# A change to a kernel

A Trainium2 kernel in raw Bass. Each change is traced through the code before it is run; then its result is given, and at the end why.

## The inputs

From the reference program:

~~~python
D_MODEL = 1024
BATCH = 1
SEQ = 1024
DEPTH = 2
DEC_BATCH = 8
DEC_SEQ = 8
PAST_LEN = 8192
PAGE_SIZE = 128
N_MIXERS = 2
N_RET_LAYERS = (DEPTH + 1) // 2
N_SSM_LAYERS = DEPTH // 2
RET_HEADS = 4
RET_DK = D_MODEL // RET_HEADS
RET_DV = 2 * RET_DK
RET_VW = RET_HEADS * RET_DV
RET_IN = 2 * RET_HEADS * RET_DK + 2 * RET_VW
SSM_DINNER = 2 * D_MODEL
SSM_HEADDIM = 64
SSM_HEADS = SSM_DINNER // SSM_HEADDIM
SSM_GROUPS = 8
SSM_DSTATE = 128
SSM_CONV = 4
SSM_CONVDIM = SSM_DINNER + 2 * SSM_GROUPS * SSM_DSTATE
SSM_IN = 2 * SSM_DINNER + 2 * SSM_GROUPS * SSM_DSTATE + SSM_HEADS
CHUNK = 128
ROPE_BASE = 10000.0
EPS = 1e-6
kernel_name = "retnet_mamba2_interleaved_decode_step"
_drawn_inputs = setup_inputs
def setup_inputs(seed: int = 0) -> dict:
    key = jax.random.key(seed)
    ks = jax.random.split(key, 24)
    nr, ns = N_RET_LAYERS, N_SSM_LAYERS
    f32 = jnp.float32
    dt0 = jnp.exp(jax.random.uniform(ks[17], (ns, SSM_HEADS), f32) * (math.log(0.1) - math.log(0.001)) + math.log(0.001))
    return {
        "x_prompt": jax.random.normal(ks[0], (BATCH, SEQ, D_MODEL), f32),
        "x_sample": jax.random.normal(ks[1], (DEC_BATCH, DEC_SEQ, D_MODEL), f32),
        "state_ret": 0.1 * jax.random.normal(ks[2], (nr, DEC_BATCH, RET_HEADS, RET_DK, RET_DV), f32),
        "state_ssm": 0.1 * jax.random.normal(ks[3], (ns, DEC_BATCH, SSM_HEADS, SSM_DSTATE, SSM_HEADDIM), f32),
        "state_conv": jax.random.normal(ks[4], (ns, DEC_BATCH, SSM_CONV - 1, SSM_CONVDIM), f32),
        "ret_norm": 1.0 + 0.02 * jax.random.normal(ks[5], (nr, D_MODEL), f32),
        "ret_w_in": jax.random.normal(ks[6], (nr, D_MODEL, RET_IN), f32) * D_MODEL ** -0.5,
        "ret_head_norm": 1.0 + 0.02 * jax.random.normal(ks[7], (nr, RET_VW), f32),
        "ret_w_out": jax.random.normal(ks[8], (nr, RET_VW, D_MODEL), f32) * RET_VW ** -0.5,
        "ssm_norm": 1.0 + 0.02 * jax.random.normal(ks[9], (ns, D_MODEL), f32),
        "ssm_w_in": jax.random.normal(ks[10], (ns, D_MODEL, SSM_IN), f32) * D_MODEL ** -0.5,
        "ssm_conv_w": jax.random.normal(ks[11], (ns, SSM_CONV, SSM_CONVDIM), f32) * SSM_CONV ** -0.5,
        "ssm_conv_b": 0.01 * jax.random.normal(ks[12], (ns, SSM_CONVDIM), f32),
        "ssm_dt_bias": dt0 + jnp.log(-jnp.expm1(-dt0)),
        "ssm_a_log": jnp.log(jax.random.uniform(ks[13], (ns, SSM_HEADS), f32, 1.0, 16.0)),
        "ssm_d": 1.0 + 0.02 * jax.random.normal(ks[14], (ns, SSM_HEADS), f32),
        "ssm_gate_norm": 1.0 + 0.02 * jax.random.normal(ks[15], (ns, SSM_DINNER), f32),
        "ssm_w_out": jax.random.normal(ks[16], (ns, SSM_DINNER, D_MODEL), f32) * SSM_DINNER ** -0.5,
        "final_norm": 1.0 + 0.02 * jax.random.normal(ks[18], (D_MODEL,), f32),
    }
def setup_inputs(seed=0):
    import zlib
    import numpy as np
    out = dict(_drawn_inputs(seed))
    spreads = {}
    factors = {'ret_head_norm': 3.385,
     'ssm_conv_b': 3.686,
     'ssm_d': 7.986,
     'ssm_gate_norm': 4.233,
     'final_norm': 2.895}
    for name, (base, spread) in spreads.items():
        noise = np.random.default_rng([zlib.crc32(name.encode()), seed]).standard_normal(out[name].shape)
        drawn = base * np.exp(spread * noise) if base else spread * noise
        out[name] = __import__('jax').numpy.asarray(drawn.astype(out[name].dtype))
    for name, factor in factors.items():
        out[name] = (out[name] * factor).astype(out[name].dtype)
    return out
~~~

## The kernel

This version passes the check below. Parts that the changes do not touch are left out, as marked.

~~~python
import numpy as np
import concourse.bass as bass
from concourse import mybir
from contextlib import ExitStack
F32 = mybir.dt.float32
F32R = mybir.dt.float32r
ALU = mybir.AluOpType
ACT = mybir.ActivationFunctionType
P = 128
D = 1024
SEQ = 1024
DB, DS = 8, 8
NS = DB * DS
T = SEQ + NS
KD = D // P
BLK = 4
TB = T // BLK
BANK = 512
NCH = SEQ // P
RH, RDK, RDV = 4, 256, 512
RIN = 2 * RH * RDK + 2 * RH * RDV
INNER = 2 * D
KI = INNER // P
SG, SHG, SDS, SHD = 8, 4, 128, 64
# ... lines 25 to 32 left out
CROWS = TAP + 1 + DB * (TAP - 1)
B = 8
def shape_constants():
# ... lines 36 to 46 left out
    rdec = np.zeros((RH, P, P + NS))
    rdec[:, :, :P] = decay
    rdec[:, :NS, P:] = decay_s / gam[:, None, None] ** (t % DS + 1)[None, None, :]
    rq = np.broadcast_to(gam[:, None, None] ** (i[None, None, :] + 1), (RH, P, P))
    rcol = np.zeros((RH, P, 5))
    rcol[:, :, 0] = gam[:, None] ** (P - 1 - i)[None, :] * scale
    rcol[:, :, 1] = gam[:, None] ** (DS - 1 - i % DS)[None, :] * scale
    rcol[:, :, 2] = (gam ** P)[:, None]
    rcol[:, :, 3] = (gam ** DS)[:, None]
    rcol[:, :, 4] = gam[:, None] ** (i % DS + 1)[None, :]
    far = -1e30
    f = np.float32
    return {
        "ident": np.eye(P, dtype=f),
        "ones": np.ones((P, P), f),
        "cos": np.cos(ang.astype(f)).astype(f),
        "sin": np.sin(ang.astype(f)).astype(f),
        "rdec": rdec.astype(f), "rq": np.ascontiguousarray(rq).astype(f),
        "rcol": rcol.astype(f),
        "seqcol_twice": (i[:, None] % NS // DS == np.arange(DB)[None, :]).astype(f),
        "seqcol": (t[:, None] // DS == np.arange(DB)[None, :]).astype(f),
        "least": np.where(i[:, None] <= i[None, :], -far, far).astype(f),
        "least_s": np.where(same & (t[:, None] <= t[None, :]), -far, far).astype(f),
        "upto": (i[:, None] <= i[None, :]).astype(f),
        "upto_s": (same & (t[:, None] <= t[None, :])).astype(f),
        "same_s": same.astype(f),
    }
def dma_wait(eng, sem, n):
    eng.wait_ge(sem, 16 * n)
# ... lines 76 to 82 stand in the diff
    NT, NH = len(TILES), len(TILES) // 2
    XB, TP = 3, 3
    ORDER = (0, 1, 2, 3, 4, 5, 6)
    ORDER_1 = (0, 2, 5, 3, 1, 4, 6)
    A11, S2, A12, S3, S1, A22, S4 = range(7)
    A21 = S4
    B11, T2, B21, T3, T1, T4, B22 = range(7)
    SPLIT = (B11, B21, B22, T3, T1, T2, T4)
    ADDED = {T1: 1, T3: 2, T2: 3, T4: 4}
    SLOT, SLOT_1 = (0, 1, 2, 3, 0, 1, 2), (0, 0, 2, 1, 2, 3, 1)
    kinds = ["copy"] * (INNER // P // 2) + ["rope"] * (RH * RDK // P) + ["gate"] * (INNER // P // 2)
    ROPE = kinds.index("rope")
    COLS = {"copy": 2 * RH * RDK // P, "rope": -2 * ROPE, "gate": 0}
    w_v = A["ret_w_in"][0, :, :].rearrange("(k p) n -> p k n", p=P)
    sample = A["x_sample"].rearrange("b s d -> (b s) d")
    with ExitStack() as ctx:
        xh = sb(ctx, "x1hi", [P, 7, KH, HT], F32R)
        with ExitStack() as c:
# ... lines 101 to 106 left out
        ident = sb(ctx, "x1ident", [P, P], F32)
# ... lines 108 to 127 left out
        x_in = [sem(f"x1_in{t}") for t in range(NT)]
        (ident_in, gain_in, eps_in, squared, log, root, normed, turned, x_raw, x_hi, x22, s1_raw, s3_raw, s2_raw, s4_raw, s_hi,
         xa, xs1, xs3, xs2, xs4, s4_hi) = (sem("x1_" + n) for n in (
             "ident_in", "gain_in", "eps_in", "squared", "log", "root", "normed", "turned", "raw", "hi", "22", "s1_raw", "s3_raw",
             "s2_raw", "s4_raw", "s_hi", "a", "s1", "s3", "s2", "s4", "s4_hi"))
        units, taken, raw_first = sem("y1_units"), sem("y1_taken"), sem("x1_raw_first")
        raw_in, raw_done, added, w_high, w_low, tables_in = (
            sem("w1_" + n) for n in ("raw_in", "raw_done", "added", "high", "low", "tables_in"))
        mm, s1_done, c11, u2_done, u3_done, u4_done, c22, c21, c12, crossed, roped, tanhed, gated = (
            sem("y1_" + n) for n in ("mm", "s1", "c11", "u2", "u3", "u4", "c22", "c21", "c12", "crossed", "roped", "tanhed", "gated"))
        stored = [sem("y1_stored0"), sem("y1_stored1")]
# ... lines 139 to 163 left out
        with nc.Block() as block:
            @block.sync
            def _(sp):
# ... lines 167 to 179 left out
                def store(u, v, s, kind):
                    for j in range(2):
# ... lines 182 to 186 left out
                        if kind == "gate":
                            sp.wait_ge(gated, 4 * u - 4 * kinds.index("gate") + 3 + j)
                        if kind == "rope":
                            chunks, rows = (x[bass.ds(u - ROPE, 1), ..., j, :] for x in qk_out)
                        else:
                            at = (0 if kind == "copy" else 4) + 2 * s + j
                            chunks, rows = (x[bass.ds(v - kinds.index(kind) // 2, 1), ..., at, :] for x in vg_out)
                        sp.dma_start(chunks.rearrange("o c p t -> p (o c) t"),
                                     C[s][:, j, 0:SEQ].rearrange("p (c t) -> p c t", t=P)).then_inc(stored[s], 16)
# ... lines 196 to 201 stand in the diff
                        sp.wait_ge(raw_done, u + 2)
                        load_raw(u + 2, kinds[u + 2] if isinstance(v, int) else kind)
                sp.dma_start(ident[:, :], A["ident"]).then_inc(ident_in, 16)
                load_x(0)
                sp.dma_start(gB[:, :], A["ret_norm"][0, :].unsqueeze(0).to_broadcast([P, D])).then_inc(gain_in, 16)
                load_x(1)
                load_x(2)
                load_raw(0, kinds[0])
                for t in range(XB, NT):
                    load_x(t)
                sp.wait_ge(raw_done, 1)
                load_raw(1, kinds[1])
                sp.wait_ge(s1_raw, 2)
                sp.dma_start(cos[:, :], A["cos"]).then_inc(tables_in, 16)
# ... lines 216 to 223 stand in the diff
                    for k in range(KH):
                        for j, (w, x) in enumerate(((wh, xh), (wh, xl), (wl, xh))):
                            last = nc.tensor.matmul(bank[:, 2 * at + i, 0:HB], w[s][:, idx, k, :],
                                                    x[:, idx, k, i * HB:(i + 1) * HB],
                                                    start=(k == 0 and j == 0), stop=(k == KH - 1 and j == 2))
                    if i == 1:
                        last.then_inc(mm, 1)
                def weights(u, idx):
                    pe.wait_ge(w_low, 7 * u + SPLIT.index(idx) + 1)
                def turn(t):
# ... lines 234 to 237 left out
                    for k in range(KD):
                        last = nc.tensor.transpose(turn_ps[t % TP][:, k * w:(k + 1) * w], xin[0:w, t % XB, k * P:(k + 1) * P],
                                                   ident[0:w, 0:w])
# ... lines 241 to 255 left out
                def first_pair():
# ... lines 257 to 273 left out
                    pe.sem_inc(mm, 7)
# ... lines 275 to 321 left out
            def _(act):
                def high(u, s, idxs):
                    for idx in idxs:
                        if idx in ADDED:
                            act.wait_ge(added, 4 * u + ADDED[idx])
                            src = wr[s][:, idx, :, :]
                        else:
                            act.wait_ge(raw_in, 32 * u + 32)
                            src = raw[:, 1 if idx == B22 else 0, slice(0, KH) if idx == B11 else slice(KH, KD), :]
                        nc.scalar.activation(wh[s][:, idx, :, :], src, ACT.Copy).then_inc(w_high, 1)
# ... lines 332 to 336 left out
                def roots(t):
# ... lines 338 to 340 left out
                    nc.scalar.activation(junk[0:w, 0:D], xin[0:w, t % XB, :], ACT.Square, accum_out=m).then_inc(squared, 1)
                    act.wait_ge(squared, t + 1)
                    nc.scalar.activation(m, m, ACT.Ln, bias=eps[0:w, 0:1], scale=1.0 / D).then_inc(log, 1)
# ... lines 344 to 359 left out
                def save_first(u):
                    act.wait_ge(mm, 7 * u + 1)
# ... lines 362 to 368 left out
                def pair(v, s, kind, prev, first, last):
# ... lines 370 to 381 left out
                    if not last:
                        act.wait_ge(mm, 7 * u)
# ... lines 384 to 417 left out
            def _(pool):
                pool.wait_ge(s2_raw, NT - NH)
                pool.wait_ge(mm, 7)
# ... lines 421 to 428 left out
            def _(dve):
# ... lines 430 to 439 left out
                def low(u, s, idxs):
                    for idx in idxs:
                        dve.wait_ge(w_high, 7 * u + SPLIT.index(idx) + 1)
# ... lines 443 to 446 left out
                        src = wr[s][:, idx, :, :] if idx in ADDED else \
                            raw[:, 1 if idx == B22 else 0, slice(0, KH) if idx == B11 else slice(KH, KD), :]
                        nc.vector.tensor_tensor(wl[s][:, idx, :, :], src, wh[s][:, idx, :, :], ALU.subtract).then_inc(w_low, 1)
                        if idx == B22:
                            dve.wait_ge(w_low, 7 * u + SPLIT.index(idx) + 1)
                            dve.sem_inc(raw_done, 1)
# ... lines 453 to 457 left out
                def low_first():
# ... lines 459 to 463 left out
                    dve.sem_inc(raw_done, 1)
# ... lines 465 to 483 left out
                def low_sum(idx, i, done, n):
                    v = block(idx, i)
                    dve.wait_ge(s_hi, n)
                    nc.vector.tensor_tensor(xl[v], xr[v], xh[v], ALU.subtract).then_inc(done, 1)
                def ready(u, at, v=None, s=None):
                    dve.wait_ge(mm, 7 * u + at)
                    if v is not None and (not isinstance(v, int) or v):
                        dve.wait_ge(stored[s], 64 * v)
# ... lines 492 to 539 left out
                def gate(u, s, n, tile, half):
                    dve.wait_ge(tanhed, 4 * u - 4 * kinds.index("gate") + n + 1)
# ... lines 542 to 606 left out
                dve.sem_inc(added, 4)
# ... lines 608 to 612 left out
                low_sum(S3, 1, xs3, 2)
                dve.wait_ge(s1_raw, 2)
                for i in range(2):
                    dve.wait_ge(s4_raw, i + 1)
                    low_sum(S2, i, xs2, 3 + i)
                dve.wait_ge(taken, 8)
                for done in (s1_done, c11, u2_done, u3_done, u4_done, c22, c21, c12):
# ... lines 620 to 641 stand in the diff
        vhi, vlo = sb(ctx, "r_vhi", [P, RDV], F32R), sb(ctx, "r_vlo", [P, RDV], F32R)
        qd = sb(ctx, "r_qd", [P, 2, NK, P], F32)
        step = 2 * NS + NS // DB
# ... lines 645 to 662 stand in the diff
        cr_ps = ps(ctx, "r_cr", [P, RDV])
# ... lines 664 to 676 stand in the diff
        def wait(eng, s, n):
            if n > 0:
                eng.wait_ge(s, n)
        def chunk_turn(t):
            h, c = divmod(t, NCH)
            return 9 * h + (c if c < 2 else c + 1)
        def samples_turn(h):
            return 9 * h + 2
        def chunk_y(t):
            h, c = divmod(t, NCH)
            return t if h == 0 else 9 * h + c - (c == 0)
        def samples_y(h):
            return 9 * h + 9 - (h == RH - 1)
        def loaded(eng, t):
            dma_wait(eng, chunk_in[t % SL], 3 * (t // SL + 1))
        def spread(at):
            first = slice(at, at + (DB - 1) * step)
            return (qm[:, :, first].rearrange("p k (b t) -> p k b t", t=step)[:, :, :, 0:OWN],
                    qm[:, :, (DB - 1) * step + at:(DB - 1) * step + at + OWN])
# ... lines 696 to 699 left out
        with nc.Block() as block:
            @block.sync
            def _(sp):
                def load_samples(h):
                    wait(sp, v_ev, samples_turn(h - 1) + 1)
                    wait(sp, k_ev, samples_turn(h - 1) + 1)
                    wait(sp, sc_ev, samples_turn(h - 1) + 1)
                    wait(sp, q_own, h)
                    for dst, src in ((qs[:, :, :], qk_in[1][h]), (kks[:, :, 0, :], qk_in[1][RH + h]),
                                     (kks[:, :, 1, :], qk_in[1][RH + h]), (vvs[:, :, 0, :], vg_in[1][h][:, 0:NV, :]),
                                     (vvs[:, :, 1, :], vg_in[1][h][:, 0:NV, :])):
                        sp.dma_start(dst, src).then_inc(samples_in, 16)
                def load_gates(h):
                    if h:
# ... lines 714 to 725 stand in the diff
                def store_gated(t):
                    h, c = divmod(t, NCH)
                    sp.wait_ge(gated, chunk_y(t) + 1)
                    sp.dma_start(g_dram[0][c][:, h * NV:(h + 1) * NV, :], gn[:, t % 2, :, :]).then_inc(g_out[t % 2], 16)
                def store_samples(h):
                    sp.wait_ge(gated, samples_y(h) + 1)
                    sp.dma_start(g_dram[1][:, h * NV:(h + 1) * NV, :], gns[:, :, :]).then_inc(g_out[2], 16)
                def store_sums(t):
                    h, c = divmod(t, NCH)
                    sp.wait_ge(ss_ev, chunk_y(t) + 1)
                    sp.dma_start(ss_dram[h:h + 1, c * P:(c + 1) * P], ssr[:, t % 2, :]).then_inc(ss_out[t % 2], 16)
# ... lines 737 to 756 stand in the diff
                    h, c = divmod(t, NCH)
                    if t >= 2:
                        load_state(t)
                    if c == 1 and h:
                        store_sums(t - 1)
                        store_samples(h - 1)
                        load_gates(h)
                    if t + SL < STEPS:
                        load_chunk(t + SL)
                    if h == RH - 1:
                        if c == 0:
                            weights.load_gain(sp)
                        for k in range(2 * c, 2 * c + 2):
                            weights.load(sp, k)
# ... lines 771 to 775 left out
                    if c == 2 and h + 1 < RH:
                        load_samples(h + 1)
                store_sums(STEPS - 1)
                store_samples(RH - 1)
                store_sample_sums(RH - 1)
# ... lines 781 to 785 left out
            def _(pe):
                dma_wait(pe, early, 3)
                def turn(n, sums, kT_in, vT_in):
                    wait(pe, v_ev, n)
                    for k in range(NV):
                        last = nc.tensor.transpose(v_ps[:, k * P:(k + 1) * P], vT_in(k), ident[:, :])
                    last.then_inc(v_t, 1)
                    wait(pe, k_ev, n)
                    wait(pe, sc_ev, n)
# ... lines 795 to 797 left out
                    last.then_inc(k_t, 1)
# ... lines 799 to 801 left out
                def turn_samples(h, sums):
                    dma_wait(pe, samples_in, 5 * (h + 1))
                    turn(samples_turn(h), sums, lambda k: kks[:, k, :, :].rearrange("p a t -> p (a t)"),
                         lambda k: vvs[:, k, :, :].rearrange("p a t -> p (a t)"))
                def scores(n, sums, qT_in, kT_in, r):
                    pe.wait_ge(k_ev, n + 1)
                    wait(pe, sc_ev, n)
# ... lines 809 to 812 left out
                    last.then_inc(sc_mm, 1)
                def chunk_scores(t, sums):
                    scores(chunk_turn(t), sums, qk[:, t % SL, 0:NK, :], qk[:, t % SL, NK:2 * NK, :], P)
                def squares(m, r, turned, scored):
                    pe.wait_ge(k_ev, turned)
                    pe.wait_ge(sc_ev, scored)
                    pe.wait_ge(sq_sum, m + 1)
                    wait(pe, ss_ev, m)
                    nc.tensor.matmul(ss_ps[:, 0:r], ones[:, :], sq[:, 0, 0:r], start=True, stop=True).then_inc(ss_mm, 1)
                def sample(x):
                    h, c = divmod(x, NCH)
                    pe.wait_ge(s_low, x + 1)
                    if c == 0:
                        pe.wait_ge(q_own, h + 1)
# ... lines 827 to 832 left out
                    if c == 0:
                        pe.wait_ge(sc_ev, samples_turn(h) + 1)
                        pe.wait_ge(v_ev, samples_turn(h) + 1)
# ... lines 836 to 850 left out
                def states(t):
                    n = chunk_turn(t)
                    pe.wait_ge(k_ev, n + 1)
                    pe.wait_ge(v_ev, n + 1)
# ... lines 855 to 859 left out
                def chunk_rows(t):
                    h, c = divmod(t, NCH)
                    pe.wait_ge(sc_ev, chunk_turn(t) + 1)
                    wait(pe, gated, chunk_y(t))
                    if c:
                        pe.wait_ge(q_dec, 7 * h + c)
# ... lines 866 to 875 left out
                dma_wait(pe, consts, 3)
                pe.wait_ge(zeroed, 2)
                pe.wait_ge(paired, 1)
# ... lines 879 to 910 left out
            def _(act):
                dma_wait(act, early, 3)
                def prepare(t):
                    h, n = t // NCH, chunk_turn(t)
                    if t >= 2:
                        act.wait_ge(y_mm, chunk_y(t - 2) + 1)
                    act.wait_ge(v_t, n + 1)
                    nc.scalar.activation(v[:, t % 2, :], v_ps[:, :], ACT.Copy).then_inc(v_ev, 1)
                    act.wait_ge(k_t, n + 1)
                    nc.scalar.activation(kt[:, t % 2, :], k_ps[:, :], ACT.Copy, scale=rcol[:, h, 0:1]).then_inc(k_ev, 1)
                def samples_by_tokens(h):
                    n = samples_turn(h)
                    act.wait_ge(v_t, n + 1)
                    nc.scalar.activation(vs, v_ps[0:NS, :], ACT.Copy)
                    nc.scalar.activation(vhi[:, :], v_ps[:, :], ACT.Copy).then_inc(v_ev, 1)
                    act.wait_ge(k_t, n + 1)
                    nc.scalar.activation(ktf, k_ps[NS:P, :], ACT.Copy, scale=rcol[NS:P, h, 1:2])
                    nc.scalar.activation(kts[:, :], k_ps[:, :], ACT.Copy, scale=rcol[:, h, 1:2]).then_inc(k_ev, 1)
                def queries_high(h):
                    dma_wait(act, samples_in, 5 * (h + 1))
                    wait(act, cr_mm, NCH * h)
                    for hi, src in zip(spread(0), by_sequence()):
                        last = nc.scalar.activation(hi, src, ACT.Copy)
                    last.then_inc(q_hi, 1)
                def state_high(x):
                    dma_wait(act, state_in[x % 2], x // 2 + 1)
                    wait(act, cr_mm, x)
                    nc.scalar.activation(s_hi, s_in[:, x % 2, :, :], ACT.Copy).then_inc(s_high, 1)
                def own(x):
                    act.wait_ge(halves, 2 * (x // NCH + 1))
                    wait(act, sb_mm, x - 1)
                    nc.scalar.activation(ktm[:, x % 2, :], kts[:, :], ACT.Copy,
                                         scale=seqcol[:, x % NCH:x % NCH + 1]).then_inc(k_own, 1)
                def square(m, r):
                    act.wait_ge(y_mm, m + 1)
                    wait(act, ss_mm, m)
                    nc.scalar.activation(sq[:, :, 0:r], y_ps[:, :, 0:r], ACT.Square).then_inc(squared, 1)
                def take_sums(t):
                    act.wait_ge(ss_mm, chunk_y(t) + 1)
                    if t >= 2:
                        dma_wait(act, ss_out[t % 2], t // 2)
                    nc.scalar.activation(ssr[:, t % 2, :], ss_ps[0:1, :], ACT.Copy).then_inc(ss_ev, 1)
                def take_sample_sums(h):
                    act.wait_ge(ss_mm, samples_y(h) + 1)
                    if h:
                        dma_wait(act, ss_out[2], h)
                    nc.scalar.activation(ssr[:, 2, 0:NS], ss_ps[0:1, 0:NS], ACT.Copy).then_inc(ss_ev, 1)
                def take_cross(h):
# ... lines 959 to 961 left out
                    nc.scalar.activation(crs[:, :], cr_ps[:, :], ACT.Copy, scale=rcol[:, h, 4:5]).then_inc(cr_ev, 1)
                def store_sample(x):
                    act.wait_ge(sb_add, x + 1)
                    act.dma_start(head_rows(O["ret_sample"][:, x % NCH], x // NCH), s_out[:, x % 2, :, :]).then_inc(state_out[x % 2], 16)
                def store_state(h):
                    act.wait_ge(st_add, NCH * (h + 1))
                    act.dma_start(head_rows(O["ret_prompt"][:, 0], h), S[:, :, :]).then_inc(S_out, 16)
                prepare(0)
                dma_wait(act, consts, 3)
                act.wait_ge(zeroed, 2)
                for t in range(STEPS):
                    h, c = divmod(t, NCH)
# ... lines 974 to 1015 left out
                dma_wait(act, S_out, RH)
            @block.gpsimd
            def _(pool):
                dma_wait(pool, consts, 3)
# ... lines 1020 to 1025 left out
                def prepare(t):
                    h, c = divmod(t, NCH)
                    if c:
                        loaded(pool, t)
                        if t >= 2:
                            pool.wait_ge(y_mm, chunk_y(t - 2) + 1)
                        nc.gpsimd.tensor_tensor(qd[:, t % 2, :, :], qk[:, t % SL, 0:NK, :],
                                                rq[:, h:h + 1, :].to_broadcast([P, NK, P]), ALU.mult).then_inc(q_dec, 1)
                def queries_low(h):
                    pool.wait_ge(q_hi, h + 1)
                    for lo, hi, src in zip(spread(NS), spread(0), by_sequence()):
                        last = nc.gpsimd.tensor_tensor(lo, src, hi, ALU.subtract)
                    last.then_inc(q_own, 1)
                nc.gpsimd.memset(vlo[NS:P, :].bitcast(F32), 0.0).then_inc(zeroed, 1)
                pool.wait_ge(zeroed, 1)
                nc.gpsimd.memset(qm[:, :, :].bitcast(F32), 0.0).then_inc(zeroed, 1)
                pool.wait_ge(zeroed, 2)
# ... lines 1043 to 1053 left out
            def _(dve):
                dma_wait(dve, early, 3)
                def decay_scores(n, h, dst, c0, r):
                    dve.wait_ge(sc_mm, n + 1)
                    nc.vector.tensor_tensor(dst, sc_ps[0:r, 0:r], rdec[0:r, h, c0:c0 + r], ALU.mult).then_inc(sc_ev, 1)
                def chunk_decay(t):
                    decay_scores(chunk_turn(t), t // NCH, sc[:, t % 2, :], 0, P)
                def gate(t):
                    dve.wait_ge(squared, chunk_y(t) + 1)
# ... lines 1063 to 1065 left out
                    nc.vector.tensor_tensor(gn[:, t % 2, :, :], y_ps[:, :, :], vg[:, t % SL, NV:2 * NV, :], ALU.mult).then_inc(gated, 1)
                def gate_samples(h):
# ... lines 1068 to 1070 left out
                    dma_wait(dve, gates_in, h + 1)
# ... lines 1072 to 1081 left out
                def first_state(t):
                    dve.wait_ge(st_mm, t + 1)
                    if t:
                        dma_wait(dve, S_out, t // NCH)
                    nc.vector.tensor_copy(S[:, :, :], st_ps[:, :, :]).then_inc(st_add, 1)
                def next_state(t):
                    dve.wait_ge(st_mm, t + 1)
                    dve.wait_ge(y_mm, chunk_y(t) + 1)
# ... lines 1090 to 1092 left out
                def sample_halves(h):
                    n = samples_turn(h)
                    dve.wait_ge(v_ev, n + 1)
                    nc.vector.tensor_tensor(vlo[0:NS, :], vs, vhi[0:NS, :], ALU.subtract).then_inc(halves, 1)
                    dve.wait_ge(k_ev, n + 1)
                    nc.vector.tensor_tensor(kts[NS:P, :], ktf, kts[NS:P, :], ALU.subtract).then_inc(halves, 1)
                chunk_decay(0)
                nc.vector.tensor_tensor(pairs[:, :], ident[:, 0:NS], ident[:, NS:P], ALU.add).then_inc(paired, 1)
                dma_wait(dve, consts, 3)
# ... lines 1102 to 1127 left out
def phase_ssd(nc, sb, ps, sem, A, O, room, xn_dram, params, rows_dram, dtail, lnb, etot, etot_s, g_dram, ss_dram, weights, stale):
# ... lines 1129 to 1133 left out
    H, NT = SHEADS, NCH + 1
# ... lines 1135 to 1138 left out
    with ExitStack() as ctx:
        SL = 4
        DH = 2
        hi, lo, raw, whi, wlo, mid, th, zb_even = room
# ... lines 1143 to 1145 left out
        ident, ones = sb(ctx, "s_ident", [P, P], F32), sb(ctx, "s_ones", [P, P], F32)
# ... lines 1147 to 1149 left out
        seqcol = sb(ctx, "s_seqcol", [NS, DB], F32)
# ... lines 1151 to 1191 left out
        x_in = [sem(f"d_x_in{b}") for b in range(BLK)]
        x_high, x_low, c_in, c_turned, c_taken, d_loaded, d_high, d_low, mm, step, clamped, tr, trd, sums, rows_out = (
            sem("d_" + x) for x in ("x_high", "x_low", "c_in", "c_turned", "c_taken", "loaded", "high", "low", "mm", "step",
# ... lines 1195 to 1200 left out
        q = {n: sem("s_" + n) for n in names}
        early, consts, passed, zeroed = sem("s_early"), sem("s_consts"), sem("s_passed"), sem("s_zeroed")
        tails_turned, tails_taken, tails_stored = sem("s_tails_turned"), sem("s_tails_taken"), sem("s_tails_stored")
# ... lines 1204 to 1239 left out
        with nc.Block() as block:
            @block.sync
            def _(sp):
# ... lines 1243 to 1245 left out
                def load_sums(g, c, dst, s):
                    src = rows_dram[bass.ds(g * SHG, SHG), cols(c)]
                    sp.dma_start(dst, src.unsqueeze(0).to_broadcast([P, SHG, width(c)])).then_inc(s, 16)
                def load_chunk(g, c, used):
                    held(sp, q["gated"], used + B, passed)
                    load_sums(g, c, cr[:, c % SL, :, :], q[f"in{c % SL}"])
# ... lines 1252 to 1255 left out
                def load_state(g, c, used):
                    held(sp, q["s_mid"], used + B, passed)
                    held(sp, q["sb_mm"], used + B, passed)
                    src = A["state_ssm"][0, c, bass.ds(g * SHG, SHG), :, :]
# ... lines 1260 to 1533 left out
            def _(act):
# ... lines 1535 to 1538 left out
                def evacuate(G, S, par, order=None):
                    j, b = S // BLK, S % BLK
                    n = S if order is None else order
                    src = pr_ps[:, n % 2, 0:TB]
# ... lines 1543 to 1691 left out
                def conv_rows():
                    for i in range(2):
                        act.wait_ge(c_turned, i + 1)
                        src = tk[:, i, 0:per * CROWS].rearrange("p (k r) -> p k r", r=CROWS)
# ... lines 1696 to 1780 left out
            def _(pool):
# ... lines 1782 to 1792 left out
                def gate(g, c, par):
# ... lines 1794 to 1804 left out
                def before_conv(G, j):
                    held(pool, q["taps"], ZS * G + j - 1 + B, passed)
                    held(pool, q["tails"], ZS * G + j - 1 + B, passed)
                    nc.gpsimd.tensor_copy(sample_cols(j % 2)[:, :, 0:TAP - 1], params[:, bass.ds(channel(G, j), 1), TAP + 1:CROWS
                                          ].rearrange("p o (b t) -> p (o b) t", b=DB)).then_inc(q["pre"], 1)
                def keep_tails(G, j, units=None):
# ... lines 1811 to 1814 left out
                    nc.gpsimd.tensor_copy(tails[:, bass.ds(m, 1), TAP - 1:CTAIL].rearrange(
                        "p o (b t) -> p (o b) t", b=DB), sample_cols(j % 2)[:, :, DS:]).then_inc(q["tails"], 1)
# ... lines 1817 to 1852 left out
                for s in range(2):
                    nc.gpsimd.memset(mid[:, s, 0:TAP - 1], 0.0).then_inc(zeroed, 1)
# ... lines 1855 to 1864 left out
                nc.gpsimd.memset(bm[NS:P, :, :], 0.0).then_inc(zeroed, 1)
                nc.gpsimd.memset(vts[NS:P, :, :], 0.0).then_inc(zeroed, 1)
                nc.gpsimd.memset(decs[NS:P, :, :], 0.0).then_inc(zeroed, 1)
                pool.wait_ge(zeroed, 5)
                for s in range(2):
                    nc.gpsimd.memset(xtok[:, s, :], 0.0).then_inc(zeroed, 1)
                nc.gpsimd.memset(xtoks[:, :], 0.0).then_inc(zeroed, 1)
                pool.wait_ge(zeroed, 8)
# ... lines 1873 to 1884 left out
            def _(dve):
# ... lines 1886 to 1936 left out
                def decay_scores(g, c, dst):
                    n, r = prep(g, c), width(c)
                    dve.wait_ge(q["dec"], n + 1 + B)
                    dve.wait_ge(q["sc_mm"], n + 1 + B)
# ... lines 1941 to 1960 left out
                def sample_state(g, c):
# ... lines 1962 to 1964 left out
                    dve.wait_ge(q[f"stored{s}"], 16 * (4 * g + c // 2) + B)
# ... lines 1966 to 2018 left out
                def steps_by_tokens():
                    for i, dst in enumerate((dt_tok, la)):
                        dve.wait_ge(tr, i + 1)
                        src = tk[:, i, 0:NT * H].rearrange("p (c h) -> p c h", h=H)
                        nc.vector.tensor_copy(dst[:, 0:NCH, :], src[:, 0:NCH, :])
                        nc.vector.tensor_copy(dst[0:NS, NCH, :], src[0:NS, NCH, :]).then_inc(trd, 1)
                    dve.wait_ge(trd, 4)
                    nc.vector.tensor_tensor(lam[:, :, :], dseq[:, :].unsqueeze(2).to_broadcast([NS, DB, H]),
                                            la[0:NS, NCH, :].unsqueeze(1).to_broadcast([NS, DB, H]), ALU.mult).then_inc(trd, 1)
# ... lines 2028 to 2074 left out
                dma_wait(dve, early, 1)
                chunk_mask(0, 0)
                decay_scores(0, 0, dec[:, 0, :, :])
                dma_wait(dve, consts, 4)
                dve.wait_ge(zeroed, 8)
                group(0, 0)
                with dve.Fori(0, 2) as i:
                    group(2 * i + 1, 1)
                    group(2 * i + 2, 0)
                group(5, 1)
                group(6, 0, beyond=False)
# ... lines 2086 to 2091 stand in the diff
    def load_gain(eng):
        eng.dma_start(hn[:, :], gain.rearrange("(k p) -> p k", p=P), allow_slow_non_contiguous=True).then_inc(hn_in, 16)
    def load(eng, k):
        eng.dma_start(raw[:, k, :], w[k * P:(k + 1) * P, :]).then_inc(w_in[k], 16)
    def high(act, k):
        if k == 0:
            dma_wait(act, hn_in, 1)
        dma_wait(act, w_in[k], 1)
        nc.scalar.activation(whi[:, k, :], raw[:, k, :], ACT.Copy, scale=hn[:, k:k + 1]).then_inc(high_done, 1)
    def low(dve, k):
# ... lines 2102 to 2104 left out
        nc.vector.scalar_tensor_tensor(wlo[:, k, :], raw[:, k, :], hn[:, k:k + 1], whi[:, k, :],
                                       ALU.mult, ALU.subtract).then_inc(low_done, 1)
    parts = Weights()
    parts.load_gain, parts.load, parts.high, parts.low = load_gain, load, high, low
    return parts
def phase_mix(nc, sb, ps, sem, tag, A, whi, wlo, NG, scale, g_dram, ss_dram, resid, gain, stale, h_dram=None,
              turned_dram=None, y=None):
    NT, PARTS, KP = NCH + 1, 4, KI // 4
    per = KI // NG
    rows = [P if t < NCH else NS for t in range(NT)]
    halves = [slice(i * BANK, (i + 1) * BANK) for i in range(D // BANK)]
    with ExitStack() as ctx:
# ... lines 2117 to 2123 left out
        ident = sb(ctx, tag + "ident", [P, P], F32)
# ... lines 2125 to 2128 left out
        g_in = [[sem(f"{tag}g_in{s}{i}") for i in range(PARTS)] for s in range(2)]
        ss_in, res_in, h_out, x_out = ([sem(f"{tag}{n}{s}") for s in range(2)] for n in ("ss_in", "res_in", "h_out", "x_out"))
        consts, ready, g_log, g_root, scaled, hi_done, lo_done, mm, added, squared, log, root, normed, turned, xT_done = (
            sem(tag + n) for n in ("consts", "ready", "g_log", "g_root", "scaled", "hi_done", "lo_done", "mm", "added",
# ... lines 2133 to 2139 left out
        with nc.Block() as block:
            @block.sync
            def _(sp):
# ... lines 2143 to 2147 left out
                def load_sums(t):
                    if t >= 2:
                        sp.wait_ge(scaled, part(t - 2, PARTS - 1))
                    src = ss_dram[:, t * P:t * P + rows[t]].unsqueeze(0).to_broadcast([P, NG, rows[t]])
                    sp.dma_start(ri[:, t % 2, :, 0:rows[t]], src).then_inc(ss_in[t % 2], 16)
# ... lines 2153 to 2169 left out
                for t in range(2):
# ... lines 2171 to 2174 left out
                    if t == 0:
                        sp.dma_start(gB[:, :], gain.unsqueeze(0).to_broadcast([P, D])).then_inc(consts, 16)
                        sp.dma_start(ident[:, :], A["ident"]).then_inc(consts, 16)
# ... lines 2178 to 2193 left out
            def _(pe):
# ... lines 2195 to 2201 left out
                def turn(t):
                    r = rows[t]
                    pe.wait_ge(normed, t + 1)
                    if t == 0:
                        dma_wait(pe, consts, 2)
# ... lines 2207 to 2212 left out
                for t in range(NT):
                    if t >= 2:
                        pe.wait_ge(added, t - 1)
                    for i in range(PARTS):
# ... lines 2217 to 2219 left out
                        if i == PARTS - 1:
                            last.then_inc(mm, 1)
# ... lines 2222 to 2226 left out
            def _(act):
# ... lines 2228 to 2235 left out
                def high(t, i):
                    act.wait_ge(scaled, part(t, i))
                    if t >= 2 and i == 0:
                        act.wait_ge(mm, t - 1)
# ... lines 2240 to 2246 left out
                for t in range(NT):
# ... lines 2248 to 2259 left out
                    nc.scalar.activation(ms[0:r, t:t + 1], ms[0:r, t:t + 1], ACT.Ln, bias=eps[0:r, 0:1],
                                         scale=1.0 / D).then_inc(log, 1)
# ... lines 2262 to 2273 left out
            def _(dve):
# ... lines 2275 to 2291 left out
                dma_wait(dve, consts, 2)
                for t in range(NT):
                    r = rows[t]
                    dve.wait_ge(mm, t + 1)
# ... lines 2296 to 2309 left out
_OUTS = [("y_prompt", (1, SEQ, D)), ("y_sample", (DB, DS, D)),
         ("ret_prompt", (1, 1, RH, RDK, RDV)), ("ret_sample", (1, DB, RH, RDK, RDV)),
         ("ssm_prompt", (1, 1, SHEADS, SDS, SHD)), ("ssm_sample", (1, DB, SHEADS, SDS, SHD)),
         ("conv_prompt", (1, 1, TAP - 1, CONVDIM)), ("conv_sample", (1, DB, TAP - 1, CONVDIM))]
def program(nc, A, O):
    with ExitStack() as top:
        def sb(ctx, name, shape, dt):
            return ctx.enter_context(nc.sbuf_tensor(name, shape, dt))
        def ps(ctx, name, shape):
            return ctx.enter_context(nc.psum_tensor(name, shape, F32))
        in_use = []
        def sem(name):
            in_use.append(nc.alloc_semaphore(name=name))
            return in_use[-1]
        def finished():
            stale = list(in_use)
            in_use.clear()
            return stale
        def release(stale):
            for x in stale:
                nc.release_semaphore(x)
        def scratch(name, shape):
            return nc.dram_tensor(name, shape, F32, kind="Internal").ap()
        h1_dram, xn_dram = scratch("h1", (T, D)), scratch("xn2T", (D, T))
        g1_dram, g2_dram = ((scratch(x, (NCH, P, KI, P)), scratch(x + "s", (P, KI, NS))) for x in ("g1T", "g2T"))
        ss1_dram, ss2_dram = scratch("ss1", (RH, T)), scratch("ss2", (SG, T))
# ... lines 2336 to 2342 stand in the diff
            whi = sb(c, "w2hi", [P, KI, D], F32R)
            with ExitStack() as c1:
                raw = sb(c1, "w2raw", [P, KI, D], F32)
# ... lines 2346 to 2353 stand in the diff
                      tokens(A["x_prompt"], A["x_sample"]), A["ssm_norm"][0, :], before, h_dram=h1_dram, turned_dram=xn_dram)
        release(before)
        rows_dram = scratch("sums", (SHEADS, T))
        with ExitStack() as keep:
            dtail, lnb = (sb(keep, x, [P, NCH + 1, SHEADS], F32) for x in ("dtail", "lnb"))
            etot = sb(keep, "etot", [P, NCH, SHEADS], F32)
            etot_s = sb(keep, "etot_s", [P, DB, SHEADS], F32)
            steps = (dtail, lnb, etot, etot_s)
            params = sb(keep, "params", [P, CONVDIM // P, CROWS], F32)
            hn = sb(keep, "hn4", [P, KI], F32)
            with ExitStack() as c:
# ... lines 2365 to 2369 left out
            with ExitStack() as c:
                whi = sb(c, "w4hi", [P, KI, D], F32R)
                with ExitStack() as c1:
                    raw = sb(c1, "w4raw", [P, KI, D], F32)
                wlo = sb(c, "w4lo", [P, KI, D], F32R)
                before = finished()
                weights = split_weights(nc, sem, "w4", A["ssm_w_out"][0, :, :], A["ssm_gate_norm"][0, :], hn, raw, whi, wlo)
                with ExitStack() as c1:
                    sb(c1, "room_rest", [P, 2 * KD * T + 6 * KD * P + 3 * CINW + zw - 2 * KI * D], F32)
                    phase_ssd(nc, sb, ps, sem, A, O, shared, xn_dram, params, rows_dram, *steps, g2_dram, ss2_dram, weights, before)
                release(before)
                phase_mix(nc, sb, ps, sem, "p4", A, whi, wlo, SG, 1.0 / (INNER // SG), g2_dram, ss2_dram,
                          lambda t: h1_dram[P * t:min(P * t + P, T), :], A["final_norm"], [],
                          y=tokens(O["y_prompt"], O["y_sample"]))
def kernel(**inputs):
# ... lines 2385 to 2388 left out
    A = {n: nc.dram_tensor(f"in_{n}", arrays[f"in_{n}"].shape, F32, kind="ExternalInput").ap() for n in _INS}
    for n, a in shape_constants().items():
        arrays[f"const_{n}"] = a
        A[n] = nc.dram_tensor(f"const_{n}", a.shape, F32, kind="ExternalInput").ap()
    O = {n: nc.dram_tensor(f"out_{n}", s, F32, kind="ExternalOutput").ap() for n, s in _OUTS}
# ... lines 2394 to 2396 left out
~~~

## The check

Each version is built for the chip and then run in the instruction-level simulator with its race detector on. The run must end, and the outputs must be finite and agree with the reference within bounds. A version can fail by a data race, a semaphore race, a deadlock, NaN or inf, wrong values, a read of memory that it has not written, or a refusal by the build. The simulator fills memory that was never written with NaN and refuses most reads of bytes that still belong to an earlier tile.

## Change 1, to the kernel above

~~~diff
--- before.py
+++ after.py
@@ -76,7 +76,7 @@
 def held(eng, sem, value, passed):
     eng.wait_ge(sem, value)
     eng.sem_inc(passed, 1)
-def phase_heads(nc, sb, ps, sem, A, qk_out, vg_out):
+def phase_heads(nc, sb, ps, sem, A, qk_out, vg_out, first_loads):
     PAIRS, KH, HT = RIN // P // 2, KD // 2, T // 2
     HB = HT // 2
     TILES = [(h, P * j, min(P, HT - P * j)) for h in range(2) for j in range((HT + P - 1) // P)]
@@ -196,6 +196,14 @@
                         sp.dma_start(rows.rearrange("o p t -> p (o t)"), C[s][:, j, SEQ:T]).then_inc(stored[s], 16)
                 def pair(v, s, kind, prev, first, last):
                     u = 2 * v + s
+                    if last:
+                        done = kinds.index("gate") // 2 + 1
+                        dma_wait(sp, stored[0], 4 * done)
+                        dma_wait(sp, stored[1], 4 * done)
+                        sp.wait_ge(mm, 7 * u)
+                        first_loads.constants(sp)
+                        for t in range(3):
+                            first_loads.chunk(sp, t)
                     if not first:
                         store(u - 1, v - 1 + s, 1 - s, prev)
                     if not isinstance(v, int) or u + 2 < PAIRS:
@@ -216,8 +224,7 @@
                 sp.dma_start(sin[:, :], A["sin"]).then_inc(tables_in, 16)
                 over_pairs(sp, pair)
                 store(PAIRS - 1, PAIRS // 2 - 1, 1, "gate")
-                for s in range(2):
-                    dma_wait(sp, stored[s], 2 * PAIRS)
+                first_loads.rows_out = [(stored[s], 2 * PAIRS) for s in range(2)]
             @block.tensor
             def _(pe):
                 def part(s, idx, i, at):
@@ -620,22 +627,24 @@
                     dve.sem_inc(done, 1)
                 over_pairs(dve, pair)
                 finish_last(PAIRS - 1, 1, "gate")
-def phase_retention(nc, sb, ps, sem, A, O, qk_in, vg_in, g_dram, ss_dram, weights, spare, stale):
+def phase_retention(nc, sb, ps, sem, A, O, qk_in, vg_in, g_dram, ss_dram, weights, spare, first_loads, stale):
     NV = RDV // P
     NK = RDK // P
     STEPS = RH * NCH
     with ExitStack() as ctx:
-        SL = 4
-        qk = sb(ctx, "r_qk", [P, SL, 2 * NK, P], F32)
-        vg = sb(ctx, "r_vg", [P, SL, 2 * NV, P], F32)
+        SL = first_loads.SL
+        qk, vg, ident, ones, rdec, rq, rcol, seqcol = first_loads.tiles
         qs, gs = sb(ctx, "r_qs", [P, NK, NS], F32), sb(ctx, "r_gs", [P, NV, NS], F32)
         kks, vvs = sb(ctx, "r_kks", [P, NK, 2, NS], F32), sb(ctx, "r_vvs", [P, NV, 2, NS], F32)
+        kts = sb(ctx, "r_kts", [P, RDK], F32R)
+        scs = sb(ctx, "r_scs", [NS, NS], F32)
+        pairs = sb(ctx, "r_pairs", [P, NS], F32)
+        sb(ctx, "r_first", [P, first_loads.words], F32)
         S = sb(ctx, "r_S", [P, NK, RDV], F32)
         s_in = sb(ctx, "r_sin", [P, 2, NK, RDV], F32)
         s_out = sb(ctx, "r_sout", [P, 2, NK, RDV], F32)
         kt = sb(ctx, "r_kt", [P, 2, RDK], F32)
         v = sb(ctx, "r_v", [P, 2, RDV], F32)
-        kts = sb(ctx, "r_kts", [P, RDK], F32R)
         ktm = sb(ctx, "r_ktm", [P, 2, RDK], F32R)
         vs_ktf = sb(ctx, "r_vs_ktf", [P, RDV], F32)
         vs, ktf = vs_ktf[0:NS, :], vs_ktf[NS:P, 0:RDK]
@@ -645,18 +654,10 @@
         qm = sb(ctx, "r_qm", [P, NK, DB * P], F32R)
         s_hi, s_lo = (spare[:, i, :].rearrange("p (k v) -> p k v", k=NK) for i in range(2))
         sc = sb(ctx, "r_sc", [P, 2, P], F32)
-        scs = sb(ctx, "r_scs", [NS, NS], F32)
         crs = sb(ctx, "r_crs", [P, RDV], F32)
-        pairs = sb(ctx, "r_pairs", [P, NS], F32)
         sq = sb(ctx, "r_sq", [P, NV, P], F32)
         gn, gns = sb(ctx, "r_gn", [P, 2, NV, P], F32), sb(ctx, "r_gns", [P, NV, NS], F32)
         ssr = sb(ctx, "r_ssr", [1, 3, P], F32)
-        rdec = sb(ctx, "r_dec", [P, RH, P + NS], F32)
-        rq = sb(ctx, "r_rq", [P, RH, P], F32)
-        rcol = sb(ctx, "r_col", [P, RH, 5], F32)
-        seqcol = sb(ctx, "r_seqcol", [P, DB], F32)
-        ident = sb(ctx, "r_ident", [P, P], F32)
-        ones = sb(ctx, "r_ones", [P, P], F32)
         misc = ps(ctx, "r_misc", [P, BANK])
         v_ps = ps(ctx, "r_vps", [P, BANK])
         y_ps = ps(ctx, "r_y", [P, NV, P])
@@ -664,13 +665,13 @@
         st_ps = ps(ctx, "r_st", [P, NK, RDV])
         sb_ps = ps(ctx, "r_sb", [P, NK, RDV])
         k_ps, sc_ps, ss_ps = misc[:, 0:RDK], misc[:, RDK:RDK + P], misc[:, RDK + P:RDK + 2 * P]
-        chunk_in = [sem(f"r_in{i}") for i in range(SL)]
+        chunk_in, early, consts = first_loads.chunk_in, first_loads.early, first_loads.consts
         state_in, state_out = ([sem(f"r_{n}{i}") for i in range(2)] for n in ("sin", "stored"))
         g_out, ss_out = ([sem(f"r_{n}{i}") for i in range(3)] for n in ("g_out", "ss_out"))
-        (early, consts, zeroed, paired, samples_in, gates_in, S_out, k_t, v_t, sc_mm, k_ev, v_ev, sc_ev, q_dec, q_hi, q_own,
+        (zeroed, paired, samples_in, gates_in, S_out, k_t, v_t, sc_mm, k_ev, v_ev, sc_ev, q_dec, q_hi, q_own,
          y_mm, squared, sq_half, sq_sum, gated, ss_mm, ss_ev, st_mm, st_add, s_high, s_low, cr_mm, cr_ev, k_own, halves,
          sb_mm, sb_add) = (sem("r_" + n) for n in (
-             "early", "consts", "zeroed", "paired", "samples_in", "gates_in", "S_out", "k_t", "v_t", "sc_mm", "k_ev", "v_ev",
+             "zeroed", "paired", "samples_in", "gates_in", "S_out", "k_t", "v_t", "sc_mm", "k_ev", "v_ev",
              "sc_ev", "q_dec", "q_hi", "q_own", "y_mm", "squared", "sq_half", "sq_sum", "gated", "ss_mm", "ss_ev", "st_mm",
              "st_add", "s_high", "s_low", "cr_mm", "cr_ev", "k_own", "halves", "sb_mm", "sb_add"))
         OWN = NS // DB
@@ -714,12 +715,9 @@
                         sp.wait_ge(gated, samples_y(h - 1) + 1)
                     sp.dma_start(gs[:, :, :], vg_in[1][h][:, NV:2 * NV, :]).then_inc(gates_in, 16)
                 def load_chunk(t):
-                    h, c = divmod(t, NCH)
                     if t >= SL:
                         sp.wait_ge(gated, chunk_y(t - SL) + 1)
-                    for dst, src in ((qk[:, t % SL, 0:NK, :], qk_in[0][h]), (qk[:, t % SL, NK:2 * NK, :], qk_in[0][RH + h]),
-                                     (vg[:, t % SL, :, :], vg_in[0][h])):
-                        sp.dma_start(dst, src[c]).then_inc(chunk_in[t % SL], 16)
+                    first_loads.chunk(sp, t)
                 def load_state(x):
                     wait(sp, sb_add, x - 1)
                     sp.dma_start(s_in[:, x % 2, :, :], head_rows(A["state_ret"][:, x % NCH], x // NCH)).then_inc(state_in[x % 2], 16)
@@ -737,20 +735,13 @@
                 def store_sample_sums(h):
                     sp.wait_ge(ss_ev, samples_y(h) + 1)
                     sp.dma_start(ss_dram[h:h + 1, SEQ:T], ssr[:, 2, 0:NS]).then_inc(ss_out[2], 16)
-                for dst, src in ((ident, A["ident"]), (rcol, A["rcol"].rearrange("h p n -> p h n")),
-                                 (rdec, A["rdec"].rearrange("h p n -> p h n"))):
-                    sp.dma_start(dst[:], src).then_inc(early, 16)
-                load_chunk(0)
-                for dst, src in ((rq, A["rq"].rearrange("h p n -> p h n")), (ones, A["ones"]),
-                                 (seqcol, A["seqcol_twice"])):
-                    sp.dma_start(dst[:], src).then_inc(consts, 16)
-                load_chunk(1)
                 load_samples(0)
-                load_gates(0)
                 load_state(0)
                 load_state(1)
-                load_chunk(2)
                 load_chunk(3)
+                load_gates(0)
+                for done, n in first_loads.rows_out:
+                    dma_wait(sp, done, n)
                 for x in stale:
                     sp.sem_clear(x)
                 for t in range(STEPS):
@@ -2086,6 +2077,34 @@
                 group(7, 1, more=False)
 class Weights:
     pass
+class FirstLoads:
+    pass
+def first_loads_of(nc, sb, A, qk_in, vg_in):
+    NK, NV, SL = RDK // P, RDV // P, 4
+    with ExitStack() as c:
+        sb(c, "room_first", [P, 2 * KI * D + 1536], F32)
+        ident, ones = sb(c, "r_ident", [P, P], F32), sb(c, "r_ones", [P, P], F32)
+        rdec, rq = sb(c, "r_dec", [P, RH, P + NS], F32), sb(c, "r_rq", [P, RH, P], F32)
+        rcol, seqcol = sb(c, "r_col", [P, RH, 8], F32), sb(c, "r_seqcol", [P, DB], F32)
+        qk, vg = sb(c, "r_qk", [P, SL, 2 * NK, P], F32), sb(c, "r_vg", [P, SL, 2 * NV, P], F32)
+    chunk_in = [nc.alloc_semaphore(name=f"r_in{i}") for i in range(SL)]
+    early, consts = (nc.alloc_semaphore(name="r_" + n) for n in ("early", "consts"))
+    def constants(sp):
+        for dst, src in ((ident, A["ident"]), (rdec, A["rdec"].rearrange("h p n -> p h n"))):
+            sp.dma_start(dst[:], src).then_inc(early, 16)
+        sp.dma_start(rcol[:, :, 0:5], A["rcol"].rearrange("h p n -> p h n")).then_inc(early, 16)
+        for dst, src in ((rq, A["rq"].rearrange("h p n -> p h n")), (ones, A["ones"]), (seqcol, A["seqcol_twice"])):
+            sp.dma_start(dst[:], src).then_inc(consts, 16)
+    def chunk(sp, t):
+        h, c = divmod(t, NCH)
+        for dst, src in ((qk[:, t % SL, 0:NK, :], qk_in[0][h]), (qk[:, t % SL, NK:2 * NK, :], qk_in[0][RH + h]),
+                         (vg[:, t % SL, :, :], vg_in[0][h])):
+            sp.dma_start(dst, src[c]).then_inc(chunk_in[t % SL], 16)
+    parts = FirstLoads()
+    parts.SL, parts.words = SL, SL * (2 * NK + 2 * NV) * P + 2 * P + RH * (2 * P + NS) + RH * 8 + DB
+    parts.tiles, parts.chunk_in, parts.early, parts.consts = (qk, vg, ident, ones, rdec, rq, rcol, seqcol), chunk_in, early, consts
+    parts.constants, parts.chunk = constants, chunk
+    return parts
 def split_weights(nc, sem, tag, w, gain, hn, raw, whi, wlo):
     w_in = [sem(f"{tag}w_in{k}") for k in range(KI)]
     hn_in, high_done, low_done = sem(tag + "hn_in"), sem(tag + "w_high"), sem(tag + "w_low")
@@ -2336,7 +2355,8 @@
         NK, NV = RDK // P, RDV // P
         qk_dram = scratch("ret_qk", (2 * RH, NCH, P, NK, P)), scratch("ret_qks", (2 * RH, P, NK, NS))
         vg_dram = scratch("ret_vg", (RH, NCH, P, 2 * NV, P)), scratch("ret_vgs", (RH, P, 2 * NV, NS))
-        phase_heads(nc, sb, ps, sem, A, qk_dram, vg_dram)
+        first_loads = first_loads_of(nc, sb, A, qk_dram, vg_dram)
+        phase_heads(nc, sb, ps, sem, A, qk_dram, vg_dram, first_loads)
         def tokens(prompt, sample):
             return lambda t: prompt[0, P * t:P * t + P, :] if t < NCH else sample.rearrange("b s d -> (b s) d")
         with ExitStack() as c:
@@ -2346,8 +2366,9 @@
             wlo = sb(c, "w2lo", [P, KI, D], F32R)
             hn = sb(c, "hn2", [P, KI], F32)
             before = finished()
+            in_use.extend(first_loads.chunk_in + [first_loads.early, first_loads.consts])
             weights = split_weights(nc, sem, "w2", A["ret_w_out"][0, :, :], A["ret_head_norm"][0, :], hn, raw, whi, wlo)
-            phase_retention(nc, sb, ps, sem, A, O, qk_dram, vg_dram, g1_dram, ss1_dram, weights, whi[:, KI - 2:KI, :], before)
+            phase_retention(nc, sb, ps, sem, A, O, qk_dram, vg_dram, g1_dram, ss1_dram, weights, whi[:, KI - 2:KI, :], first_loads, before)
             release(before)
             before = finished()
             phase_mix(nc, sb, ps, sem, "p2", A, whi, wlo, RH, 4.0 / RDV, g1_dram, ss1_dram,
~~~

### Trace

1. The hunks in order:
- `phase_heads` takes `first_loads`.
- SP's `pair` gains, when `last`: waits on `stored[0]`, `stored[1]`, `mm`, then six constant DMAs and nine chunk DMAs (t = 0..2).
- The closing `stored` waits move out of `phase_heads` into `rows_out`.
- `phase_retention` takes qk, vg, ident, ones, rdec, rq, rcol, seqcol from `first_loads.tiles`. It moves `kts`, `scs`, `pairs` up and reserves `r_first`.
- `chunk_in`, `early`, `consts` come from `first_loads`.
- `load_chunk` calls `first_loads.chunk`. The prologue now issues samples, states, chunk 3 and gates, then does the `rows_out` waits, then clears `stale`.
- `first_loads_of` allocates `room_first` and the eight tiles, then frees them. `rcol` becomes `[P, RH, 8]`.
- `program` creates `first_loads` and puts its semaphores into `in_use` after `finished()`.

2. Semaphore lifetime. `before = finished()` empties the list, then `in_use.extend(...)` adds six. They are therefore not in the `stale` list that retention clears, so counts raised by the early loads survive. `early` gets 3 × 16 (ident, rdec, rcol) for `dma_wait(pe, early, 3)`. `consts` gets 3 × 16. Each `chunk_in[i]` gets 3 × 16 per turn, matching `3 * (t // SL + 1)`. Counts agree.

3. Are the DRAM rows of chunks 0..2 stored before the early read? PAIRS = 6144/128/2 = 24. kinds has 8 copy, 8 rope, 8 gate, so the gate index is 16 and `done` = 9. Each unit makes four store DMAs (two j, prompt and samples), so `4 * done` = 36 covers v = 0..8 in each slot. Head 0 needs copy v = 0, rope units for q and k (all within v = 4..7), and gate v = 8. All are covered. Chunk 3, the head 0 samples and the head 0 gates read the same head.

4. Could that threshold be met by later stores that share the semaphore? The Trainium skill's DMA page warns of two DMAs in flight on one semaphore. Here `ready` has DVE wait `stored[s]` at `64 * v` before refilling `C[s]`. The stores of unit v = 9 follow that refill, so all 36 had landed before any later store was issued. For v = 11, u is 22 or 23, so a v ≥ 9 store has already gone out in each slot. The wait is unambiguous.

5. Removed closing waits. `first_loads.rows_out` holds `(stored[s], 48)`, and 12 units × 4 = 48. SP waits for both before `sp.sem_clear(x)` on `stored[s]` and before chunk 4 (issued in the main loop). `load_state(0)`, `load_samples(0)` and the other engines may write while the last stores still read C. Whether those bytes meet C depends on allocation lines 108 to 127, which are left out. The same lines decide whether the early loads land on dead bytes of `phase_heads`. Neither can be decided.

6. Do the handed-over tiles sit where `r_first` reserves space? `room_first` is 2·16·1024 + 1536 = 34304 words per partition, so ident starts at word 34304 from the common base. Tile sizes: ident 128, ones 128, rdec 768, rq 512, rcol 32, seqcol 8, qk 2048, vg 4096. The sum is 7720, and `words` = 6144 + 256 + 1280 + 32 + 8 = 7720. The size agrees and the tiles end at 42024.

7. The retention side, in allocation order: `whi` 16384. `raw` is freed with `c1`, and `wlo` takes its 16384, reaching 32768. `hn = sb(c, "hn2", [P, KI], F32)` adds 16, reaching 32784. Then come qs 128, gs 256, kks 256, vvs 512, kts 256, scs 64, pairs 64, a total of 1536. `r_first` therefore starts at 34320, not 34304. The 1536 in `room_first` counts exactly the seven small tiles and leaves out hn's 16 words. Nothing else is allocated between: the context lines run from `phase_heads` through `def tokens` to `with ExitStack() as c`. Padding to 32 bytes does not absorb it, since 16 words are 64 bytes and every other size is a multiple of 8 words.

8. What overlaps? `pairs` lies at 34256..34319 and ident at 34304..34431. Columns 48..63 of `pairs` are columns 0..15 of ident. At the far end `r_first` reaches 42040, past vg's 42024, so `r_S` touches nothing. The overlap is only pairs against ident.

9. Who writes those bytes? DVE, after `chunk_decay(0)`: `nc.vector.tensor_tensor(pairs[:, :], ident[:, 0:NS], ident[:, NS:P], ALU.add)`. Its columns 48..63 are made from ident columns 48..63 and 112..127, which are intact, so `pairs` itself is right. Afterwards ident column j (j < 16) holds ones at rows 48+j and 112+j and zero at row j.

10. Is it a race with PE's reads of ident? `chunk_decay(0)` waits `sc_mm` 1, which follows the transposes and scores of chunk 0. PE has `pe.wait_ge(paired, 1)` before its main part. Lines 874 to 910 are only partly shown, but those two waits bracket the write as far as printed code tells. The DMA write of ident is behind `dma_wait(dve, early, 3)`. The overwrite looks ordered rather than racing.

11. What follows? `turn` keeps using `ident[:, :]` for V, and K's transposes feed from the same `turn`. With 16 columns of the identity overwritten, the first 16 output columns of every 128-column block can no longer be the plain transpose. V feature columns and K key columns are mixed up from the turns after chunk 0. Values stay finite, and y, `ret_prompt` and `ret_sample` all depend on them. The error is of the size of the data.

12. Remaining places. `rcol[:, :, 0:5]` fills exactly the indices used (0..4). The padding is never read in printed lines. `kts`, `scs` and `pairs` keep their writers under their names. Matmul operands and engines are unchanged. SBUF growth is tens of words.

13. Weighing. The overlap of 16 words is certain on every schedule and corrupts the identity after its first use. A race with a late C store, or an early load over live bytes, is possible but rests on unprinted allocation. A refusal of the read of ident under its old handle is less likely, since all eight tiles are read through freed handles by design. The forecast is a completed run with wrong retention outputs.

Verdict before the run: it gives wrong values (chance of passing: 10 in 100).

### Result

The version read memory that it had not written, or went out of bounds.

~~~text
RuntimeError: Attempt to read data for sbuf tensor r_ident (id: 7) accessed memory that's potentially conflicting with
  - r_pairs (line 2336, 
~~~

## Trying a fix

Steps 7 to 9 found this: `hn2` takes 16 words that `room_first` leaves out, so `r_pairs` (34256 to 34319) covers the start of `r_ident` (34304). The message names that pair; its text is cut after line 2336. The placeholder must count `KI` more words.

~~~diff
--- before.py
+++ after.py
@@ -2083,5 +2083,5 @@
     NK, NV, SL = RDK // P, RDV // P, 4
     with ExitStack() as c:
-        sb(c, "room_first", [P, 2 * KI * D + 1536], F32)
+        sb(c, "room_first", [P, 2 * KI * D + KI + 1536], F32)
         ident, ones = sb(c, "r_ident", [P, P], F32), sb(c, "r_ones", [P, P], F32)
         rdec, rq = sb(c, "r_dec", [P, RH, P + NS], F32), sb(c, "r_rq", [P, RH, P], F32)
~~~

`ident` now starts at word 34320, where `r_first` starts, and `vg` ends at 42040, where `r_first` ends, so `pairs` and `S` both stay clear. No semaphore count or retention tile changes. The early tiles move 16 words up inside `phase_heads`, whose layout is left out: they could touch a live tile there. A late row store still reading `C` while retention writes is the other risk that the first fault may have hidden. Chance of passing: 77 in 100.

The patched version failed with a data race.

~~~text
RaceCondition: Single-core race (core 0)
WRITE(r_sq) without proper synchronization with prior op READ(y1out1) that updates None to 720, but this WRITE only waited on None >= 704. The prior op is SDMA packets on HWDGE queue of SP (qSPDynamicHW) engines 0,1,2,3,4,5,6,7,8,9,10,11,12,13,14,15 (#170 on engine 0).
Prior Instruction I-470 :  SP DMACopy wait:S[y1_gated]>=31 out=[dt.float32@ret_vg_set+3146496:[[1024, 128], [131072, 8], [1, 128]]] in=[dt.float32@y1out1_set:[[2176, 128], [128, 8], [1, 128]]] queue=qSPDynamicHW mode=Copy oob_is_err=True cce_op=AluOpType.bypass single_packet=False ant_dge_precooked=True  update:S[y1_stored1]+=16
Current Instruction I-8758 : ACT Activation wait:S[r_y_mm]>=1 out=[dt.float32@r_sq_set:[[512, 128], [1, 512]]] in=[dt.float32@r_y_set:[[512, 128], [1, 512]], 0, 1, 0] func=ActivationFunctionType.Square  update:S[r_squared]++1
~~~

### A second try, on top of the first

The first fault is gone; a hidden second one, left open by step 5, now shows. The prior op is SP's store of prompt rows out of `y1out1` for the last unit: its wait 31 on `y1_gated` is 4·23 − 4·16 + 3 + j with j = 0. It takes `y1_stored1` to 720, the 45th store of 48. ACT's `Square` into `r_sq`, in `square`, is ordered only after 704, the 44th. Change 1 set this off by replacing the closing `stored` waits with `rows_out`: those later waits hold SP alone, while any engine may write a tile over `C`. Every writer needs the order. Waits in each engine would then race with SP's `sem_clear` of the same semaphores, so SP must wait before `phase_heads` ends, as before; the later waits become redundant.

~~~diff
--- before.py
+++ after.py
@@ -225,5 +225,6 @@
                 over_pairs(sp, pair)
                 store(PAIRS - 1, PAIRS // 2 - 1, 1, "gate")
-                first_loads.rows_out = [(stored[s], 2 * PAIRS) for s in range(2)]
+                for s in range(2):
+                    dma_wait(sp, stored[s], 2 * PAIRS)
             @block.tensor
             def _(pe):
@@ -741,6 +742,4 @@
                 load_chunk(3)
                 load_gates(0)
-                for done, n in first_loads.rows_out:
-                    dma_wait(sp, done, n)
                 for x in stale:
                     sp.sem_clear(x)
~~~

Both waits ask for 48 stores, the total of 12 units of four, so they pass only once `C` has been read in full, and the block's end then orders all engines behind SP. The early constants and chunks 0 to 2 still go out during the last unit. Tiles and counts stay as they ran. What remains is a fault later in retention or a closing block that does not order the other engines; the kernel before change 1 relied on that same order. Chance of passing: 88 in 100.

The patched version passed the check.

The run confirms both repairs together; the patched version was not run on a chip. The closing waits cure the race but add more order than needed: every engine now waits for the last stores of `C`, so the retention prologue no longer overlaps them. The early loads stay. "SP must wait before `phase_heads` ends" is too strong: after its later waits SP could raise a new semaphore for the writers over `C`.

## Why change 1 failed

Two rules decide the case. The first is the check's own: most reads through one tile's handle are refused when another tile has since written those bytes. The reserve `r_first` lies over all eight early tiles and is never written; the run that passed shows that it alone brings no refusal. Before change 1 the retention phase allocated its tiles one after another, so no hand-summed filler had to match `hn` or the small tiles.

The second is that a wait orders the engine that makes it and those that are ordered after it. Another engine's write over `C` must be ordered after the stores that read it, as their full count shows them done. Before change 1 SP took that count inside `phase_heads`, ahead of the end of the block on which the next phase's engines relied.

A chip would be harmed by the overlap too: DVE would overwrite 16 columns of the identity, and every later transpose of the retention phase that reads those columns would no longer have an identity to work with. That follows from the code and was not run.

The trace in hindsight. Steps 6 to 9 found the first cause and its exact words. Step 13 turned it into the wrong verdict. It asked only about "the read of ident under its old handle", answered that all eight tiles are read that way "by design", and rated a refusal unlikely. Step 8 had just shown that `pairs`, a tile with a writer of its own, holds part of `ident`, while nothing writes `r_first` under its own name. Wrong values would need the run to get past that read.

Step 5 left the late stores of `C` open and step 13 kept them as a possible race. The first try's run shows that race once the overlap is gone, so the failing version had this second fault as well. The patched version closes both. The other counts (36 and 48 stores, 7720 words) hold.

To carry over. When tiles are allocated early and matched to a later phase by a hand-summed filler, add up every allocation that stands before the matched place in that phase, small ones like `hn` included. If another tile is written over bytes that a later read covers, forecast a refused read before wrong values. When closing waits move into one engine of the next phase, look for the other engines that write over the bytes those waits protected.
